# Start-up: four separate buffers for the first adaLN weight loads, and a reordered first normalisation on ScalarE and VectorE

A Trainium2 kernel in raw Bass, reviewed for correctness before it was run.

## The reference

~~~python
import math
import jax, jax.numpy as jnp
from jax import lax
import numpy as np
D_MODEL = 1024
BATCH = 1
SEQ = 512
DEPTH = 2
GRID_W = 64
CTX_LEN = 256
N_EVEN = (DEPTH + 1) // 2
N_ODD = DEPTH // 2
EPS = 1e-6
NA_HEADS = 8
NA_HEAD_DIM = 64
D_A = NA_HEADS * NA_HEAD_DIM
NA_WIN_H_MAX = 8
NA_WIN_W = 16
D_B = 512
CONV_WIDTH = 31
D_IN_AB = 3 * D_A + 2 * D_B
ML_HEADS = 8
ML_QK_DIM = 64
ML_V_DIM = 128
D_CQK = ML_HEADS * ML_QK_DIM
D_CV = ML_HEADS * ML_V_DIM
ML_SHORT_CONV = 5
ML_CHUNK = 128
D_IN_C = 2 * D_CQK + 2 * D_CV + 4 * ML_HEADS
ROPE_BASE = 10000.0
D_FF = ((math.ceil(8 * D_MODEL / 3) + 255) // 256) * 256
kernel_name = 'hybrid_na_conformer_mlstm_dit_block'
def rms_norm(x, g):
    xf = x.astype(jnp.float32)
    y = xf * lax.rsqrt(jnp.mean(xf * xf, axis=-1, keepdims=True) + EPS)
    return (y * g.astype(jnp.float32)).astype(x.dtype)
def layer_norm(x, g, b):
    xf = x.astype(jnp.float32)
    mu = jnp.mean(xf, axis=-1, keepdims=True)
    var = jnp.mean(jnp.square(xf - mu), axis=-1, keepdims=True)
    y = (xf - mu) * lax.rsqrt(var + EPS)
    return (y * g.astype(jnp.float32) + b.astype(jnp.float32)).astype(x.dtype)
def modulate(x, g, shift, scale):
    return rms_norm(x, g) * (1 + scale) + shift
def depthwise_conv(x, w, b):
    width = w.shape[0]
    pad = width // 2
    y = lax.conv_general_dilated(x, w[:, None, :].astype(x.dtype), window_strides=(1,),
                                 padding=[(pad, width - 1 - pad)],
                                 dimension_numbers=('NWC', 'WIO', 'NWC'),
                                 feature_group_count=x.shape[-1])
    return y + b
def rope_1d(xa, pos):
    nf = xa.shape[-1] // 2
    inv = ROPE_BASE ** (-jnp.arange(nf, dtype=jnp.float32) / nf)
    ang = pos.astype(jnp.float32)[:, None] * inv[None, :]
    cos = jnp.cos(ang)[None, :, None, :]
    sin = jnp.sin(ang)[None, :, None, :]
    x1 = xa[..., :nf].astype(jnp.float32)
    x2 = xa[..., nf:].astype(jnp.float32)
    return jnp.concatenate([x1 * cos - x2 * sin, x1 * sin + x2 * cos], axis=-1).astype(xa.dtype)
def axial_rope(x, row_pos, col_pos):
    half = x.shape[-1] // 2
    return jnp.concatenate([rope_1d(x[..., :half], row_pos), rope_1d(x[..., half:], col_pos)], axis=-1)
def swiglu(h, w_gate, w_up, w_down):
    return (jax.nn.silu(h @ w_gate) * (h @ w_up)) @ w_down
def neighbourhood_attention(q, k, v, k_ctx, v_ctx, rpb):
    B, T, H, dh = q.shape
    rows = T // GRID_W
    win_h = min(NA_WIN_H_MAX, rows)
    n_loc = win_h * NA_WIN_W
    qg = q.reshape(B, rows, GRID_W, H, dh)
    kg = k.reshape(B, rows, GRID_W, H, dh)
    vg = v.reshape(B, rows, GRID_W, H, dh)
    col = jnp.arange(GRID_W)
    c0 = jnp.clip(col - NA_WIN_W // 2, 0, GRID_W - NA_WIN_W)
    col_idx = c0[:, None] + jnp.arange(NA_WIN_W)[None, :]
    col_rel = col_idx - col[:, None] + (NA_WIN_W - 1)
    rpb_cols = rpb[:, :, col_rel]
    def row_block(r):
        r0 = jnp.clip(r - win_h // 2, 0, rows - win_h)
        q_r = lax.dynamic_index_in_dim(qg, r, axis=1, keepdims=False)
        k_rows = lax.dynamic_slice_in_dim(kg, r0, win_h, axis=1)
        v_rows = lax.dynamic_slice_in_dim(vg, r0, win_h, axis=1)
        k_win = k_rows[:, :, col_idx]
        v_win = v_rows[:, :, col_idx]
        s_loc = jnp.einsum('bchd,bacwhd->bhcaw', q_r, k_win).astype(jnp.float32)
        row_rel = r0 + jnp.arange(win_h) - r + (NA_WIN_H_MAX - 1)
        bias = jnp.take(rpb_cols, row_rel, axis=1).transpose(0, 2, 1, 3)
        s_loc = (s_loc + bias[None].astype(jnp.float32)).reshape(B, H, GRID_W, n_loc)
        s_ctx = jnp.einsum('bchd,bnhd->bhcn', q_r, k_ctx).astype(jnp.float32)
        p = jax.nn.softmax(jnp.concatenate([s_loc, s_ctx], axis=-1), axis=-1).astype(v.dtype)
        p_loc = p[..., :n_loc].reshape(B, H, GRID_W, win_h, NA_WIN_W)
        p_ctx = p[..., n_loc:]
        return (jnp.einsum('bhcaw,bacwhd->bchd', p_loc, v_win)
                + jnp.einsum('bhcn,bnhd->bchd', p_ctx, v_ctx))
    o = lax.map(row_block, jnp.arange(rows))
    return o.transpose(1, 0, 2, 3, 4).reshape(B, T, H * dh)
def na_conv_mixer(h_lat, h_ctx, w_in, q_g, k_g, rpb, conv_w, conv_b, ln_g, ln_b, w_out, ctx_out):
    def project(h):
        B, T, _ = h.shape
        q, k, v, u, gt = jnp.split(h @ w_in, [D_A, 2 * D_A, 3 * D_A, 3 * D_A + D_B], axis=-1)
        heads = lambda a: a.reshape(B, T, NA_HEADS, NA_HEAD_DIM)
        q = rms_norm(heads(q), q_g) * NA_HEAD_DIM ** -0.5
        k = rms_norm(heads(k), k_g)
        return q, k, heads(v), u * jax.nn.sigmoid(gt)
    def conv_module(glu):
        y = depthwise_conv(glu, conv_w, conv_b)
        return jax.nn.silu(layer_norm(y, ln_g, ln_b))
    qc, kc, vc, glu_c = project(h_ctx)
    ql, kl, vl, glu_l = project(h_lat)
    att_lat = neighbourhood_attention(ql, kl, vl, kc, vc, rpb)
    out_lat = jnp.concatenate([att_lat, conv_module(glu_l)], axis=-1) @ w_out
    out_ctx = None
    if ctx_out:
        B, N = qc.shape[:2]
        s = jnp.einsum('bnhd,bmhd->bhnm', qc, kc).astype(jnp.float32)
        p = jax.nn.softmax(s, axis=-1).astype(vc.dtype)
        att_c = jnp.einsum('bhnm,bmhd->bnhd', p, vc).reshape(B, N, D_A)
        out_ctx = jnp.concatenate([att_c, conv_module(glu_c)], axis=-1) @ w_out
    return out_lat, out_ctx
def mlstm_chunkwise(q, k, v, ig, lf, state, return_h):
    B, H, T, dk = q.shape
    L = min(ML_CHUNK, T)
    nc = T // L
    def chunks(a):
        a = a.astype(jnp.float32).reshape(a.shape[:2] + (nc, L) + a.shape[3:])
        return jnp.moveaxis(a, 2, 0)
    causal = jnp.tril(jnp.ones((L, L), dtype=bool))
    def step(carry, xs):
        S, n, m = carry
        qc, kc, vc, igc, lfc = xs
        b = jnp.cumsum(lfc, axis=-1)
        b_end = b[..., -1]
        w_end = b_end[..., None] - b + igc
        m_new = jnp.maximum(b_end + m, jnp.max(w_end, axis=-1))
        decay = jnp.exp(b_end + m - m_new)
        wk = jnp.exp(w_end - m_new[..., None])
        S_new = decay[..., None, None] * S + jnp.einsum('bhl,bhlk,bhlv->bhkv', wk, kc, vc)
        n_new = decay[..., None] * n + jnp.einsum('bhl,bhlk->bhk', wk, kc)
        if not return_h:
            return (S_new, n_new, m_new), None
        g = b + m[..., None]
        dmat = jnp.where(causal, b[..., :, None] - b[..., None, :] + igc[..., None, :], -jnp.inf)
        m_q = jnp.maximum(g, jnp.max(dmat, axis=-1))
        p = jnp.exp(dmat - m_q[..., None]) * jnp.einsum('bhik,bhjk->bhij', qc, kc)
        inter = jnp.exp(g - m_q)
        num = inter[..., None] * jnp.einsum('bhik,bhkv->bhiv', qc, S) + jnp.einsum('bhij,bhjv->bhiv', p, vc)
        den = inter * jnp.einsum('bhik,bhk->bhi', qc, n) + jnp.sum(p, axis=-1)
        h = num / jnp.maximum(jnp.abs(den), jnp.exp(-m_q))[..., None]
        return (S_new, n_new, m_new), h
    carry, h = lax.scan(step, state, (chunks(q), chunks(k), chunks(v), chunks(ig), chunks(lf)))
    if return_h:
        h = jnp.moveaxis(h, 0, 2).reshape(B, H, T, -1)
    return h, carry
def mlstm_mixer(h_lat, h_ctx, w_in, conv_w, conv_b, gate_b, norm_g, w_out, row_pos, col_pos, ctx_out):
    def project(h, use_rope):
        B, T, _ = h.shape
        qk, v, o, gates = jnp.split(h @ w_in, [2 * D_CQK, 2 * D_CQK + D_CV, 2 * D_CQK + 2 * D_CV], axis=-1)
        qk = jax.nn.silu(depthwise_conv(qk, conv_w, conv_b))
        q, k = jnp.split(qk, 2, axis=-1)
        q = q.reshape(B, T, ML_HEADS, ML_QK_DIM) * ML_QK_DIM ** -0.5
        k = k.reshape(B, T, ML_HEADS, ML_QK_DIM)
        if use_rope:
            q = axial_rope(q, row_pos, col_pos)
            k = axial_rope(k, row_pos, col_pos)
        v = v.reshape(B, T, ML_HEADS, ML_V_DIM)
        heads = lambda a: jnp.transpose(a, (0, 2, 1, 3))
        g = jnp.transpose(gates.astype(jnp.float32) + gate_b.astype(jnp.float32), (0, 2, 1))
        ig_f, ig_b, fg_f, fg_b = jnp.split(g, 4, axis=1)
        return (heads(q), heads(k), heads(v), o, ig_f, ig_b,
                jax.nn.log_sigmoid(fg_f), jax.nn.log_sigmoid(fg_b))
    rev = lambda a: jnp.flip(a, axis=2)
    qc, kc, vc, oc, igf_c, igb_c, lff_c, lfb_c = project(h_ctx, False)
    ql, kl, vl, ol, igf_l, igb_l, lff_l, lfb_l = project(h_lat, True)
    B, H = ql.shape[:2]
    zero = (jnp.zeros((B, H, ML_QK_DIM, ML_V_DIM), jnp.float32),
            jnp.zeros((B, H, ML_QK_DIM), jnp.float32),
            jnp.zeros((B, H), jnp.float32))
    hcf, st_f = mlstm_chunkwise(qc, kc, vc, igf_c, lff_c, zero, ctx_out)
    hcb, st_b = mlstm_chunkwise(rev(qc), rev(kc), rev(vc), rev(igb_c), rev(lfb_c), zero, ctx_out)
    hlf, _ = mlstm_chunkwise(ql, kl, vl, igf_l, lff_l, st_f, True)
    hlb, _ = mlstm_chunkwise(rev(ql), rev(kl), rev(vl), rev(igb_l), rev(lfb_l), st_b, True)
    def finish(h, o):
        Bh, Hh, T, dv = h.shape
        h = rms_norm(jnp.transpose(h, (0, 2, 1, 3)), norm_g.reshape(Hh, dv)).reshape(Bh, T, Hh * dv)
        return (h.astype(o.dtype) * jax.nn.sigmoid(o)) @ w_out
    out_lat = finish(hlf + rev(hlb), ol)
    out_ctx = finish(hcf + rev(hcb), oc) if ctx_out else None
    return out_lat, out_ctx
def setup_inputs(seed: int = 0) -> dict:
    key = jax.random.key(seed)
    ks = iter(jax.random.split(key, 40))
    nrm = lambda shape, s: jax.random.normal(next(ks), shape, jnp.float32) * s
    D = D_MODEL
    inp = {}
    inp['x'] = nrm((BATCH, SEQ, D), 1.0)
    inp['c'] = nrm((BATCH, D), 1.0)
    inp['ctx'] = nrm((BATCH, CTX_LEN, D), 1.0)
    inp['c_ctx'] = nrm((D,), 1.0)
    inp['ada_w'] = nrm((DEPTH, D, 6 * D), 0.5 * D ** -0.5)
    inp['ada_b'] = nrm((DEPTH, 6 * D), 0.02)
    inp['norm_mix_g'] = 1.0 + nrm((DEPTH, D), 0.02)
    inp['norm_ffn_g'] = 1.0 + nrm((DEPTH, D), 0.02)
    inp['ffn_w_gate'] = nrm((DEPTH, D, D_FF), D ** -0.5)
    inp['ffn_w_up'] = nrm((DEPTH, D, D_FF), D ** -0.5)
    inp['ffn_w_down'] = nrm((DEPTH, D_FF, D), D_FF ** -0.5)
    inp['ab_w_in'] = nrm((N_EVEN, D, D_IN_AB), D ** -0.5)
    inp['na_q_norm_g'] = 1.0 + nrm((N_EVEN, NA_HEAD_DIM), 0.02)
    inp['na_k_norm_g'] = 1.0 + nrm((N_EVEN, NA_HEAD_DIM), 0.02)
    inp['na_rpb'] = nrm((N_EVEN, NA_HEADS, 2 * NA_WIN_H_MAX - 1, 2 * NA_WIN_W - 1), 0.1)
    inp['conv_w'] = nrm((N_EVEN, CONV_WIDTH, D_B), CONV_WIDTH ** -0.5)
    inp['conv_b'] = nrm((N_EVEN, D_B), 0.02)
    inp['conv_ln_g'] = 1.0 + nrm((N_EVEN, D_B), 0.02)
    inp['conv_ln_b'] = nrm((N_EVEN, D_B), 0.02)
    inp['ab_w_out'] = nrm((N_EVEN, D_A + D_B, D), (D_A + D_B) ** -0.5)
    inp['ml_w_in'] = nrm((N_ODD, D, D_IN_C), D ** -0.5)
    inp['ml_conv_w'] = nrm((N_ODD, ML_SHORT_CONV, 2 * D_CQK), ML_SHORT_CONV ** -0.5)
    inp['ml_conv_b'] = nrm((N_ODD, 2 * D_CQK), 0.02)
    inp['ml_gate_b'] = jnp.concatenate([nrm((N_ODD, 2 * ML_HEADS), 0.1),
                                        3.0 + nrm((N_ODD, 2 * ML_HEADS), 0.5)], axis=-1)
    inp['ml_norm_g'] = 1.0 + nrm((N_ODD, D_CV), 0.02)
    inp['ml_w_out'] = nrm((N_ODD, D_CV, D), D_CV ** -0.5)
    return inp
def reference(x, c, ctx, c_ctx, ada_w, ada_b, norm_mix_g, norm_ffn_g, ffn_w_gate, ffn_w_up, ffn_w_down,
              ab_w_in, na_q_norm_g, na_k_norm_g, na_rpb, conv_w, conv_b, conv_ln_g, conv_ln_b, ab_w_out,
              ml_w_in, ml_conv_w, ml_conv_b, ml_gate_b, ml_norm_g, ml_w_out):
    T = x.shape[1]
    t = jnp.arange(T)
    row_pos = t // GRID_W
    col_pos = t % GRID_W
    s_lat = jax.nn.silu(c)
    s_ctx = jax.nn.silu(c_ctx)
    for l in range(DEPTH):
        last = l == DEPTH - 1
        j = l // 2
        mod_lat = (s_lat @ ada_w[l] + ada_b[l])[:, None, :]
        mod_ctx = s_ctx @ ada_w[l] + ada_b[l]
        sh1, sc1, g1, sh2, sc2, g2 = jnp.split(mod_lat, 6, axis=-1)
        csh1, csc1, cg1, csh2, csc2, cg2 = jnp.split(mod_ctx, 6, axis=-1)
        h_lat = modulate(x, norm_mix_g[l], sh1, sc1)
        h_ctx = modulate(ctx, norm_mix_g[l], csh1, csc1)
        if l % 2 == 0:
            out_lat, out_ctx = na_conv_mixer(h_lat, h_ctx, ab_w_in[j], na_q_norm_g[j], na_k_norm_g[j], na_rpb[j],
                                             conv_w[j], conv_b[j], conv_ln_g[j], conv_ln_b[j], ab_w_out[j],
                                             not last)
        else:
            out_lat, out_ctx = mlstm_mixer(h_lat, h_ctx, ml_w_in[j], ml_conv_w[j], ml_conv_b[j], ml_gate_b[j],
                                           ml_norm_g[j], ml_w_out[j], row_pos, col_pos, not last)
        x = x + g1 * out_lat
        x = x + g2 * swiglu(modulate(x, norm_ffn_g[l], sh2, sc2), ffn_w_gate[l], ffn_w_up[l], ffn_w_down[l])
        if not last:
            ctx = ctx + cg1 * out_ctx
            ctx = ctx + cg2 * swiglu(modulate(ctx, norm_ffn_g[l], csh2, csc2),
                                     ffn_w_gate[l], ffn_w_up[l], ffn_w_down[l])
    return x
_drawn_inputs = setup_inputs
def setup_inputs(seed=0):
    import zlib
    import numpy as np
    out = dict(_drawn_inputs(seed))
    spreads = {}
    factors = {'norm_mix_g': 8.0,
     'norm_ffn_g': 6.523,
     'na_q_norm_g': 8.0,
     'na_k_norm_g': 8.0,
     'na_rpb': 8.0,
     'conv_b': 8.0,
     'conv_ln_g': 24.254,
     'conv_ln_b': 25.829,
     'ml_conv_b': 64.0,
     'ml_norm_g': 64.0}
    for name, (base, spread) in spreads.items():
        noise = np.random.default_rng([zlib.crc32(name.encode()), seed]).standard_normal(out[name].shape)
        drawn = base * np.exp(spread * noise) if base else spread * noise
        out[name] = __import__('jax').numpy.asarray(drawn.astype(out[name].dtype))
    for name, factor in factors.items():
        out[name] = (out[name] * factor).astype(out[name].dtype)
    return out
~~~

## The kernel before

This version passed the check below.

Parts that the change does not touch are left out, as marked.

~~~python
import concourse.bass as bass
from concourse import mybir
from contextlib import ExitStack
import numpy as np
D = 1024
KT = D // 128
LAT, CTX = 512, 256
T = LAT + CTX
F = 2816
FT = F // 128
GD_END = 20
GROUPS = ((0, 8), (8, 8), (16, 6))
GRID = 64
ROWS = LAT // GRID
WIN = 16
TAPS = 31
MTAPS = 5
EPS = 1e-6
BIG = 1e30
CH = LAT // 128
NC = T // 128
R_V = 0
R_AB = R_V + 4
R_O0 = R_AB + 16
R_F0 = R_O0 + 8
R_ML = R_F0 + 2 * FT + 24
R_GATE = R_ML + 16
R_O1 = R_GATE + 8
R_F1 = R_O1 + 8
NR = R_F1 + 2 * FT + 24
SM = {}
# ... lines 32 to 37 left out
NSM = _at
CN = {}
# ... lines 40 to 44 left out
NCN = _at
LOG_EXP = "natural_log_exp_and_others"
KB_OFF = (0, 64, 192, 320, 448)
VSLOT = {1: 0, 2: 1, 3: 2, 5: 3, 6: 4, 0: 5, 4: 6}
VPIECES = ((1, 64, 128), (2, 192, 128), (3, 320, 128), (5, 512, 128), (6, 640, 128), (0, 0, 64), (4, 448, 64))
# ... lines 50 to 56 left out
AB = tuple((x[0], int(x[1])) for x in "g0 u0 g1 u1 V0 q0 k0 g2 u2 V1 q1 k1 g3 u3 q2 k2 V2 q3 k3 V3".split())
AB_P = {x: p for p, x in enumerate(AB)}
AB_ROWS = tuple(R_V + hp if kind == "V" else R_AB + 4 * hp + "qkug".index(kind) for kind, hp in AB)
PRE = 10
NU = 24
SLOT_K = ((0, 3), (3, 6), (6, 8))
ADA_R = 16
TAIL = 17
# ... lines 65 to 72 left out
ORDER = ((4, 5, 0, 1, 2, 3), (5, 4, 3, 2, 1, 0))
STEP = ((2, 3, 4, 5), (5, 4, 3, 2))
NML = 24
WOVEN = 6
# ... lines 77 to 88 left out
def program(nc, A, out):
    f32, f32r = mybir.dt.float32, mybir.dt.float32r
    ACT, ALU, AX = mybir.ActivationFunctionType, mybir.AluOpType, mybir.AxisListType
    ctx = ExitStack()
    with ctx:
        def sb(name, shape, dt=f32):
            return ctx.enter_context(nc.sbuf_tensor(name, shape, dt))
        def sem(name):
            return ctx.enter_context(nc.semaphore(name))
        X = sb("X", [128, KT, T])
        with nc.sbuf_tensor("h_early", [128, 2, KT * T], f32) as h_early:
            pass
        h_hi, h_lo = sb("h_hi", [128, KT, T], f32r), sb("h_lo", [128, KT, T], f32r)
        with nc.sbuf_tensor("c_early", [128, 2, KT * T], f32) as c_early:
# ... lines 103 to 109 left out
        mod = sb("mod", [128, 96, 2])
        amod = sb("amod", [128, 4, KT, 2])
        sT = sb("sT", [128, KT, 32])
        NSCR = 11200
        scr = sb("scr", [128, NSCR])
        PS = ctx.enter_context(nc.psum_tensor("PS", [128, 8, 512], f32))
        PSf = PS[:, :, :].rearrange("p b n -> p (b n)")
        G = [PSf[:, 0:1024], PSf[:, 1024:2048]]
        x_spill = nc.dram_tensor("x_spill", (128, KT, LAT), f32, kind="Internal").ap()
        def gate_rows(v, at):
            return v[:, at:at + 58].rearrange("p (h s) -> p h s", s=2)[:, 0:29:4]
        def cn(name):
            return const[:, CN[name][0]:CN[name][1]]
        def sm(name, i, n=1):
            return small[:, SM[name][0] + i:SM[name][0] + i + n]
        ident, flip, ones = cn("ident"), cn("flip"), cn("ones")
        Xf = X[:, :, :].rearrange("p k t -> p (k t)")
        def carve(base, at, *shape):
            n = int(np.prod(shape))
            v = base[:, at:at + n]
            if len(shape) == 2:
                v = v.rearrange("p (a b) -> p a b", a=shape[0])
            if len(shape) == 3:
                v = v.rearrange("p (a b c) -> p a b c", a=shape[0], b=shape[1])
            if len(shape) == 4:
                v = v.rearrange("p (a b c d) -> p a b c d", a=shape[0], b=shape[1], c=shape[2])
            return v, at + n
        ring, at = carve(scr, 0, 2, T)
        ring0 = adaw[:, :, :].rearrange("p a n -> p (a n)")[:, 0:2 * T].rearrange("p (a n) -> p a n", a=2)
        nacc, at = carve(scr, 9216, T)
        nrs, at = carve(scr, at, T)
        assert at <= NSCR
        sg, at = carve(scr, 0, T)
        ftmp, at = carve(scr, at, T)
        adaf, at = carve(scr, 2048, 4, 1024)
        adr_f, at = carve(scr, at, 512)
        adr_0 = scr[:, 8192:9216].rearrange("p (a n) -> p a n", a=2)
        SPAN = LAT + CTX + 30
        glu0, at = carve(Xf, 0, SPAN + 30)
        glu1, at = carve(Xf, at, SPAN + 30)
        braw, at = carve(Xf, at, ROWS, 8, 32)
        vT, at = carve(Xf, at, T)
        adr_m, at = carve(Xf, at, 256)
        sq, at = carve(Xf, at, T)
        assert at <= KT * T
        glus = (glu0, glu1)
        c_up, c_dn = c_early[:, 0, 4 * T:8 * T], c_early[:, 1, 4 * T:8 * T]
        convy012, at = carve(c_dn, 0, 3, SPAN)
        dg, at = carve(c_dn, at, 2, 2, 128)
        assert at <= 4 * T
        bx1, at = carve(c_up, 0, 448 + 512 + 448)
        sgm, at = carve(c_up, at, T)
        convy3, _ = carve(c_up, 4 * T - SPAN, SPAN)
        assert at <= 4 * T - SPAN
        convy = [convy012[:, 0], convy012[:, 1], convy012[:, 2], convy3]
        Vt, at = carve(scr, 0, 7, 512)
        bx0, at = carve(scr, at, 448 + 512 + 448)
        bx = (bx0, bx1)
        qBs, at = carve(scr, at, 2, T)
        kBs, at = carve(scr, at, 2, T)
        Pb, at = carve(scr, at, 2, 2, 512)
        PTs, at = carve(scr, at, 2, 512)
        atmp, at = carve(scr, at, 16)
        assert at <= NSCR, at
        BX = (0, 448, 960)
        lnt, at = carve(h_early[:, 0], 0, 4, T)
        lnm, at = carve(h_early[:, 0], at, T)
        lno, _ = carve(h_early[:, 1], 0, 2, T)
        hsum, at = carve(Xf, 0, CH, 8, 128)
        qkr, at = carve(Xf, at, 2, 2, LAT)
        assert at <= KT * T
        m_up, m_dn = c_early[:, 0], c_early[:, 1]
        vaug_0, at = carve(m_up, 0, 2, NC, 129)
        Sst_0, at = carve(m_up, at, 2, 6, 129)
# ... lines 184 to 234 left out
        s_xp = [sem(f"x_part{i}_loaded") for i in range(4)]
        s_ada0 = [sem(f"ada_first{i}_loaded") for i in range(4)]
        s_adl = [sem("ada0_loaded"), sem("ada1_loaded")]
        s_adf = [sem(f"ada_ffn{i}_loaded") for i in range(4)]
        s_sT, s_adm, s_mod, s_amod = sem("cond_ready"), sem("ada_product_done"), sem("mod_ready"), sem("amod_ready")
        s_sz, s_adr, s_ads = sem("cond_zeroed"), sem("ada_rows_copied"), sem("ada_sums_done")
        s_nsq, s_nss, s_nrs = sem("norm_square_ready"), sem("norm_sum_done"), sem("norm_rstd_ready")
        s_nln, s_nu, s_nacc = sem("norm_log_ready"), sem("norm_scaled_ready"), sem("norm_squares_added")
        s_nhi, s_h = sem("norm_hi_ready"), sem("h_ready")
        s_hhi, s_hid = sem("hidden_hi_ready"), sem("hidden_ready")
        s_braw, s_vX, s_v = sem("bias_loaded"), sem("v_transposed"), sem("v_ready")
        s_zero, s_bx, s_pool = sem("zeroed"), sem("bias_masked"), sem("pool_step")
        s_sq, s_ss, s_ln, s_rs = sem("qk_square"), sem("qk_sum"), sem("qk_log"), sem("qk_rstd")
        s_S, s_neg, s_E, s_Pn = sem("scores_ready"), sem("neg_max_ready"), sem("exp_ready"), sem("probs_ready")
        s_mx = sem("max_ready")
        s_Tr, s_PT, s_O, s_ahi, s_alo = (sem("probs_transposed"), sem("probsT_ready"), sem("attn_done"),
                                         sem("attn_hi_ready"), sem("attn_lo_ready"))
        s_conv = sem("conv_step")
        s_sc, s_sg = sem("qk_scaled"), sem("gate_sigmoid")
        s_lns, s_lnp, s_lna, s_lnd, s_cat = sem("ln_stat_done"), sem("ln_act"), sem("ln_rstd"), sem("ln_step"), sem("cat_ready")
        s_q8, s_eps, s_xpart = sem("gain_scaled"), sem("eps_set"), sem("x_latent_updated")
        s_rel = sem('relu_done')
        s_PTa, s_rr = sem("probsT_full_ready"), sem("rsum_inverse")
        s_spill, s_back = sem("x_spilled"), sem("x_back")
        s_gw, s_wgh, s_wgl, s_g1, s_g2 = sem("gatew_loaded"), sem("gatew_hi"), sem("gatew_lo"), sem("gate_pe"), sem("gate_dve")
        s_g3, s_fn = sem("gate_act"), sem("forget_negated")
        s_pad, s_mcv, s_sil, s_rot, s_rope = sem("padded"), sem("mconv_step"), sem("silu_ready"), sem("rot_done"), sem("rope_step")
        s_kT, s_kw, s_vt1, s_vtp, s_va = sem("k_transposed"), sem("kw_ready"), sem("vt_ready"), sem("vt_transposed"), sem("vaug_ready")
        s_su, s_st = sem("update_done"), sem("state_step")
        s_kq, s_rs2, s_R, s_E2, s_ib, s_qi = (sem("kq_done"), sem("rsel_ready"), sem("R_done"), sem("E_ready"),
                                              sem("inter_ready"), sem("qi_ready"))
        s_km, s_Pm, s_num, s_den, s_hs, s_ha = (sem("kqm_ready"), sem("pm_ready"), sem("num_done"), sem("den_step"),
                                                sem("head_out"), sem("head_sum"))
        s_rn, s_rna, s_hn = sem("rms_act"), sem("rms_dve"), sem("head_normed")
        s_hT, s_og, s_otmp, s_ohi, s_ocat = (sem("headT_done"), sem("o_sigmoid"), sem("o_tmp"), sem("o_hi"), sem("ocat_ready"))
        s_out = sem("out_stored")
        block = ctx.enter_context(nc.Block())
        NORM_T = (T, T, T, LAT)
        def norm_cols(w):
            return ((0, 0, LAT), (1, LAT, T)) if NORM_T[w] == T else ((0, 0, LAT),)
        @block.sync
        def _(sp):
            trig = CN["cos"][0]
            scr_w = scr[:, 0:8192].rearrange("p (a n) -> p a n", a=8)
            sp.dma_start(small[:], A["small"]).then_inc(s_small, 16)
            for i in range(4):
                sp.dma_start(X[:, 2 * i:2 * i + 2], A["xT"][:, 2 * i:2 * i + 2]).then_inc(s_xp[i], 16)
            sp.dma_start(const[:, 0:trig], A["const"][:, 0:trig]).then_inc(s_const, 16)
            for i in range(4):
                if i >= 2:
                    sp.wait_ge(s_adm, 4 * (i - 1))
                for c in range(2):
                    to = 4 * (i % 2) + 2 * c
                    src = A["ada"][8 * c + 2 * i:8 * c + 2 * i + 2].rearrange("a p n -> p a n")
                    sp.dma_start(scr_w[:, to:to + 2], src).then_inc(s_ada0[i], 16)
                if i == 0:
                    for r in range(2):
                        sp.dma_start(raw[:, r], A["w"][AB_ROWS[r]]).then_inc(s_raw[r], 16)
            sp.dma_start(const[:, trig:NCN], A["const"][:, trig:NCN]).then_inc(s_const, 16)
            for p in range(2, 20):
                sp.wait_ge(s_lo, p - 1)
                sp.dma_start(raw[:, p % 2], A["w"][AB_ROWS[p]]).then_inc(s_raw[p % 2], 16)
            with sp.Fori(10, NR // 2) as i:
                r = sp.snap(2 * i)
                for j in range(2):
                    src = A["w"][bass.ds(sp.snap(r + j), 1)].rearrange("a p n -> p (a n)")
                    sp.wait_ge(s_lo, r + (j - 1))
                    sp.dma_start(raw[:, j], src).then_inc(s_raw[j], 16)
        @block.gpsimd
        def _(pool):
            pool.wait_ge(s_h, 8)
            for v in (glu0, glu1, bx0, bx1):
                nc.gpsimd.memset(v, 0.0).then_inc(s_zero, 1)
            for c in range(16):
                src = bass.AP(A["rpb"].tensor, 7 * 384 + 7 * 48 + 15 - c, [[384, 8], [-48, 64], [1, 32]])
                pool.dma_start(braw[8 * c:8 * c + 8].rearrange("p a h k -> p (a h) k"), src).then_inc(s_braw, 16)
            pool.wait_ge(s_braw, 256)
            pool.wait_ge(s_zero, 4)
            def masks(hp):
                if hp:
                    pool.wait_ge(s_mx, 8 * hp)
                for h in range(2):
                    H, b = 2 * hp + h, bx[h]
                    for kind, first, k0, k1, kb0, kn, keep in (
                            (0, 256, 8, 16, 8, 8, "low"), (0, 320, 16, 24, 16, 16, None), (0, 320, 24, 32, 16, 16, "high"),
                            (1, 256, 0, 16, 0, 16, "low"), (1, 384, 16, 32, 16, 16, "high"),
                            (2, 256, 0, 8, 0, 16, "low"), (2, 256, 8, 16, 0, 16, None), (2, 384, 16, 24, 16, 8, "high")):
                        dst = b[:, BX[kind] + first:BX[kind] + first + 8 * kn].rearrange("p (a k) -> p a k", a=8)
                        dst = dst[:, :, k0 - kb0:k1 - kb0]
                        src = braw[:, :, H, k0:k1]
                        if keep is None:
# ... lines 326 to 344 left out
            for n in range(16):
                hp, h, d = unit_of(n)
                H = 2 * hp + h
# ... lines 348 to 354 left out
        def split_hi(act, half, j, first=False):
# ... lines 356 to 358 left out
            nc.scalar.activation(w_hi[:, j], raw[:, j].rearrange("p (k n) -> p k n", k=KT), ACT.Copy).then_inc(s_hi, 1)
        def split_lo(dve, half, j):
            dve.wait_ge(s_hi, 2 * half + (j + 1))
            nc.vector.tensor_tensor(w_lo[:, j], raw[:, j].rearrange("p (k n) -> p k n", k=KT),
# ... lines 363 to 376 left out
        BOTH = ((0, LAT), (LAT, T))
        ONLY = ((0, LAT),)
        SSA = PSf[:, 2048:2048 + T]
        SSB = PSf[:, 3072:3072 + T]
        SSR = PSf[:, 1024:1024 + T]
# ... lines 382 to 389 left out
        OT = [PS[:, 6 if U < TAIL or U == NU - 1 else 2 + U % 2, 0:128] for U in range(NU)]
        ADP = [PSf[:, (4 + n % 2) * 512 + 8 * n:(4 + n % 2) * 512 + 8 * n + 8] for n in range(4)]
        ADM = PS[:, 7, 0:4]
        ADQ = PSf[:, 5 * 512:5 * 512 + 8]
        LAY_COLS = (BOTH, ONLY)
# ... lines 395 to 400 left out
        SSN = (SSA, SSB, SSB, SSB)
        HT = [PS[:, 2 + o % 4, :] for o in range(8)]
        ALLG = PS[:, 6, 0:192].rearrange("p (x a h) -> p x a h", x=2 * NC, a=2)
        SH1, SC1, G1, SH2, SC2, G2 = (8 * i for i in range(6))
        NORM_SH = (SH1, SH2, 48 + SH1, 48 + SH2)
        NORM_SC = (SC1, SC2, 48 + SC1, 48 + SC2)
        XUP = {1: R_O0 + 8, 2: R_ML, 3: R_O1 + 8}
# ... lines 408 to 433 left out
        def _(act):
            def ada_load(a):
                if a >= 18:
                    act.wait_ge(s_adm, a - 1)
                act.dma_start(adaw[:, a % 2], A["ada"][a]).then_inc(s_adl[a % 2], 16)
            def norm_square(w, k):
# ... lines 440 to 444 left out
            def norm_rstd(w):
# ... lines 446 to 449 left out
                nc.scalar.activation(nrs[:, 0:cols], nrs[:, 0:cols], ACT.Exp, scale=-0.5).then_inc(s_nrs, 1)
            def norm_hi(w, k):
                act.wait_ge(s_nu, 8 * w + k + 1)
                for n, (s, a, b) in enumerate(norm_cols(w)):
# ... lines 454 to 460 left out
            def ffn(layer):
                cols = NORM_T[2 * layer]  if layer == 0 else LAT
                R = R_F0 if layer == 0 else R_F1
# ... lines 464 to 471 left out
                def ada_next(na):
                    for q in range(4):
                        src = A["ada"][bass.ds(value(act, na + q), 1)].rearrange("a p n -> p (a n)")
                        if q == 0:
                            act.wait_ge(s_adm, na)
                        act.dma_start(adaf[:, q], src).then_inc(s_adf[q], 16)
                def ada_copy(na):
                    act.wait_ge(s_adm, na + 4)
                    nc.scalar.activation(adr_f, PS[:, 4], ACT.Copy).then_inc(s_adr, 1)
                for g, (f0, nf) in enumerate(GROUPS):
# ... lines 482 to 517 left out
                            split_hi(act, half + 1, 0)
                        if last:
                            split_hi(act, (NR - 2) // 2, 1)
                    R += 8
            def out_proj(layer):
                R = R_O0 if layer == 0 else R_O1
                w = 1 + 2 * layer
                nc.scalar.preload_act_table_set(LOG_EXP)
                for o in range(8):
                    if o:
                        split_hi(act, (R + o + 1) // 2, (R + o + 1) % 2)
                    if o == 7:
                        split_hi(act, (R + 9) // 2, 1)
                    x_updated(w, o)
                norm_rstd(w)
                act.wait_ge(s_mod, (20, 32)[layer])
                for k in range(KT):
                    norm_hi(w, k)
                nc.scalar.preload_act_table(ACT.Silu)
            act.wait_ge(s_small, 16)
            act.wait_ge(s_sz, 1)
            nc.scalar.activation(sT[:, :, 0:2], sm("c", 0, 16).rearrange("p (k s) -> p k s", s=2), ACT.Silu).then_inc(s_sT, 1)
            nc.scalar.preload_act_table_set(LOG_EXP)
            act.wait_ge(s_eps, 1)
            for k in range(KT):
                act.wait_ge(s_xp[k // 2], 16)
                norm_square(0, k)
            norm_rstd(0)
            for n in range(4):
                act.wait_ge(s_adm, 4 * n + 4)
                if n >= 2:
                    act.wait_ge(s_ads, n - 1)
                nc.scalar.activation(adr_0[:, n % 2], PS[:, 6 + n % 2], ACT.Copy).then_inc(s_adr, 1)
                if n == 0:
                    split_hi(act, 0, 0, first=True)
                    split_hi(act, 0, 1, first=True)
                if n:
                    act.wait_ge(s_mod, n)
                    norm_hi(0, 2 * n - 2)
                    norm_hi(0, 2 * n - 1)
            act.wait_ge(s_mod, 4)
            norm_hi(0, 6)
            norm_hi(0, 7)
            def split_next(p):
                split_hi(act, p // 2, p % 2)
            def v_out(i):
                p = AB_P["V", i]
                evicting(act, p)
                if i:
                    act.wait_ge(s_vX, i)
                g = ab_dst(p)
                gr = g[:, 0:LAT].rearrange("p (a c) -> p a c", a=ROWS)
                nc.scalar.activation(vT[:, 0:64].rearrange("p (a c) -> p a c", a=8), gr[:, :, 0:8], ACT.Copy)
                for b in range(3):
                    nc.scalar.activation(vT[:, 64 + 128 * b:192 + 128 * b].rearrange("p (a c) -> p a c", a=8),
                                         gr[:, :, 8 + 16 * b:24 + 16 * b], ACT.Copy)
                nc.scalar.activation(vT[:, 448:512].rearrange("p (a c) -> p a c", a=8), gr[:, :, 56:64], ACT.Copy)
                nc.scalar.activation(vT[:, LAT:T], g[:, LAT:T], ACT.Copy).then_inc(s_gf[p % 2], 1)
            def q_out(p, hp):
                g, qB = ab_dst(p), qBs[:, hp % 2]
                evicting(act, p)
                if hp >= 2:
                    act.wait_ge(s_S, 6 * hp - 6)
                nc.scalar.activation(qB[:, 0:LAT].rearrange("p (c a) -> p a c", a=ROWS),
                                     g[:, 0:LAT].rearrange("p (a c) -> p a c", a=ROWS), ACT.Copy)
                nc.scalar.activation(qB[:, LAT:T], g[:, LAT:T], ACT.Copy).then_inc(s_gf[p % 2], 1)
            def k_out(p, hp):
                g, kB = ab_dst(p), kBs[:, hp % 2]
                gr = g[:, 0:LAT].rearrange("p (a c) -> p a c", a=ROWS)
                evicting(act, p)
                if hp >= 2:
                    act.wait_ge(s_S, 6 * hp - 6)
                for b, n in enumerate((8, 16, 16, 16, 8)):
                    c0 = (0, 8, 24, 40, 56)[b]
                    nc.scalar.activation(kB[:, KB_OFF[b]:KB_OFF[b] + 8 * n].rearrange("p (a c) -> p a c", a=ROWS),
                                         gr[:, :, c0:c0 + n], ACT.Copy)
                nc.scalar.activation(kB[:, LAT:T], g[:, LAT:T], ACT.Copy).then_inc(s_gf[p % 2], 1)
            def qk_square(p, m):
                src = (qBs, kBs)[m % 2][:, m // 2 % 2]
# ... lines 597 to 650 left out
            def ada_rows_out(r):
                act.wait_ge(s_adm, 16 + 2 * r + 2)
                if r:
                    act.wait_ge(s_ads, 4 + r)
# ... lines 655 to 738 left out
            norm_rstd(2)
            act.wait_ge(s_mod, 24)
            for k in range(KT):
                norm_hi(2, k)
            def ml_split(i):
                split_hi(act, (R_ML + i) // 2, i % 2)
# ... lines 745 to 900 left out
        def _(dve):
            V = nc.vector
# ... lines 903 to 929 left out
            def mod_add(a, n, src):
                b = small[:, SM["ada_b"][0]:SM["ada_b"][1]]
                V.tensor_tensor(mod[:, a:a + n], src, b[:, a:a + n, None].to_broadcast([128, n, 2]), ALU.add)\
                    .then_inc(s_mod, 1)
            def gain(w, g):
                V.scalar_tensor_tensor(out=amod[:, w], in0=mod[:, NORM_SC[w]:NORM_SC[w] + 8], scalar=1.0,
# ... lines 936 to 945 left out
            def ffn(layer):
                cols = T if layer == 0 else LAT
                segs = norm_cols(2 * layer + 1) if layer == 0 else ((0, 0, LAT),)
                R = R_F0 if layer == 0 else R_F1
                def hidden(half, i, n):
                    split_lo(dve, half + 1, 0)
                    dve.wait_ge(s_gf[0], half + 1)
                    dve.wait_ge(s_gemm, 2 * half + 2)
# ... lines 954 to 958 left out
                def ada_mods(a, rnd):
                    dve.wait_ge(s_ads, rnd + 1)
                    b = small[:, SM["ada_b"][0]:SM["ada_b"][1]]
                    V.tensor_tensor(mod[:, bass.ds(a, 4)], ADQ.rearrange("p (a s) -> p a s", s=2),
                                    b[:, bass.ds(a, 4)][:, :, None].to_broadcast([128, 4, 2]), ALU.add)\
                        .then_inc(s_mod, 1)
                for g, (f0, nf) in enumerate(GROUPS):
                    if g == 0:
                        hidden(R // 2, 0, layer * FT)
                    with dve.Fori(1 if g == 0 else 0, nf) as i:
                        half = dve.snap(i + R // 2)
                        n = dve.snap(i + layer * FT + f0)
                        split_lo(dve, half, 1)
                        hidden(half, i, n)
                    R += 2 * nf
                    if layer == 0 and g == 2:
                        for o in range(8):
                            split_lo(dve, (R + o + 1) // 2, (R + o + 1) % 2)
                            residual((R + o) // 2, o % 2, o, 48 * layer + G2, segs)
                            if o == 0:
                                dve.wait_ge(s_mod, 24)
                                gain(2, sm("mix_g", 8, 8))
                            if o == 4:
# ... lines 982 to 984 left out
                            if o == 7:
                                split_lo(dve, (R + 9) // 2, 1)
                            if o % 2:
                                ada_mods(78 + 2 * o, 28 + o // 2)
                            if 0 < o < 7:
                                norm_add(2, o)
                    else:
                        last = 1 if (layer == 1 and g == 2) else 0
                        with dve.Fori(0, 4 - last) as i:
                            half = dve.snap(i + R // 2)
                            o = dve.snap(2 * i)
                            split_lo(dve, half, 1)
                            residual(half, 0, o, 48 * layer + G2, segs)
                            split_lo(dve, half + 1, 0)
                            residual(half, 1, o + 1, 48 * layer + G2, segs)
                            if layer == 0:
                                ada_mods(dve.snap(4 * i + (48 + 16 * g)), dve.snap(i + (20 + 4 * g)))
                        if last:
                            half = (NR - 2) // 2
                            split_lo(dve, half, 1)
                            residual(half, 0, 6, 48 * layer + G2, segs)
                            residual(half, 1, 7, 48 * layer + G2, segs)
                    R += 8
            def out_proj(layer, segs):
                R = R_O0 if layer == 0 else R_O1
                w = 1 + 2 * layer
                for o in range(8):
                    if o:
                        split_lo(dve, (R + o + 1) // 2, (R + o + 1) % 2)
                    residual((R + o) // 2, o % 2, o, 48 * layer + G1, segs)
                    if 0 < o < 7:
                        norm_add(w, o)
                split_lo(dve, (R + 9) // 2, 1)
            V.memset(sT[:], 0.0).then_inc(s_sz, 1)
            V.memset(eps[:], EPS).then_inc(s_eps, 1)
            dve.wait_ge(s_small, 16)
            V.tensor_scalar(qg8[:], sm("q_g", 0), 0.125, None, ALU.mult).then_inc(s_q8, 1)
            for k in range(1, 7):
                norm_add(0, k)
            pairs = mod[:, 0:16].rearrange("p (c k) s -> p c k s", c=2)
            bias = small[:, SM["ada_b"][0]:SM["ada_b"][0] + 16].rearrange("p (c k) -> p c k", c=2)
            for n in range(4):
                ks2 = slice(2 * n, 2 * n + 2)
                dve.wait_ge(s_ads, n + 1)
                V.tensor_tensor(pairs[:, :, ks2], ADP[n].rearrange("p (c k s) -> p c k s", c=2, k=2),
                                bias[:, :, ks2, None].to_broadcast([128, 2, 2, 2]), ALU.add).then_inc(s_mod, 1)
                dve.wait_ge(s_mod, n + 1)
                V.scalar_tensor_tensor(out=amod[:, 0, ks2], in0=mod[:, SC1 + 2 * n:SC1 + 2 * n + 2], scalar=1.0,
                                       in1=sm("mix_g", 2 * n, 2)[:, :, None].to_broadcast([128, 2, 2]),
                                       op0=ALU.add, op1=ALU.mult).then_inc(s_amod, 1)
                if n == 0:
                    split_lo(dve, 0, 0)
                    split_lo(dve, 0, 1)
                    dve.wait_ge(s_nss, 1)
                    dve.wait_ge(s_nrs, 1)
                dve.wait_ge(s_amod, n + 1)
                norm_scaled(0, 2 * n)
                norm_scaled(0, 2 * n + 1)
                norm_lo(0, 2 * n)
                norm_lo(0, 2 * n + 1)
            def split_rest(p):
                split_lo(dve, p // 2, p % 2)
            def v_in(i):
                at = v_base(i)
                dve.wait_ge(s_vX, i + 1)
                V.tensor_copy(Vt[:, 0:5, 128 * i:128 * i + 128],
                              PSf[:, at:at + 640].rearrange("p (b f) -> p b f", b=5)).then_inc(s_v, 1)
                V.tensor_copy(Vt[0:64, 5:7, 128 * i:128 * i + 128],
                              PSf[0:64, at + 640:at + 896].rearrange("p (b f) -> p b f", b=2)).then_inc(s_v, 1)
            cs = [0]
            def conv_steps(n):
                for _ in range(n):
                    i, j = cs[0] // TAPS, cs[0] % TAPS
                    y, src, w = convy[i], glus[i % 2][:, j:j + SPAN], sm("conv_w", TAPS * i + j)
                    if j:
                        dve.wait_ge(s_conv, cs[0])
                        V.scalar_tensor_tensor(out=y, in0=src, scalar=w, in1=y, op0=ALU.mult, op1=ALU.add)\
                            .then_inc(s_conv, 1)
                    else:
                        evicted(dve, AB_P["u", i])
                        V.tensor_scalar(y, src, w, sm("conv_b", i), ALU.mult, ALU.add).then_inc(s_conv, 1)
                    cs[0] += 1
            def glu_out(p, i):
                g, dst = ab_dst(p), glus[i % 2]
                evicting(dve, p)
                dve.wait_ge(s_sg, i + 1)
                if i >= 2:
                    assert cs[0] >= TAPS * (i - 1)
                    dve.wait_ge(s_conv, TAPS * (i - 1))
                V.tensor_tensor(dst[:, 15:15 + LAT], g[:, 0:LAT], sgm[:, 0:LAT], ALU.mult)
                V.tensor_tensor(dst[:, 557:557 + CTX], g[:, LAT:T], sgm[:, LAT:T], ALU.mult).then_inc(s_gf[p % 2], 1)
            def qk_scale(m):
                dst, gn = (qBs, kBs)[m % 2][:, m // 2 % 2], (qg8[:], sm("k_g", 0))[m % 2]
                dve.wait_ge(s_rs, m + 1)
                V.scalar_tensor_tensor(out=dst, in0=dst, scalar=gn, in1=sq, op0=ALU.mult, op1=ALU.mult).then_inc(s_sc, 1)
# ... lines 1080 to 1142 left out
            TAPS_AT = 6 * (5,) + 5 * (6,) + 4 * (5,)
# ... lines 1144 to 1182 left out
            assert cs[0] == 4 * TAPS, cs[0]
            dve.wait_ge(s_mod, 20)
            gain(1, sm("ffn_g", 0, 8))
            dve.wait_ge(s_amod, 5)
# ... lines 1187 to 1195 left out
            norm(2)
            dve.wait_ge(s_mod, 32)
            gain(3, sm("ffn_g", 8, 8))
            g2 = [0]
# ... lines 1200 to 1209 left out
            def ml_split(i):
                split_lo(dve, (R_ML + i) // 2, i % 2)
            def short_conv(hp, x, j0=0, j1=MTAPS):
                pad, y, n = ((qpad, qs, LAT), (kpad, ks, LAT + 4 + CTX))[x]
# ... lines 1214 to 1246 left out
            def states(hp, d):
# ... lines 1248 to 1250 left out
                S = Sst[hp % 2]
# ... lines 1252 to 1278 left out
            def finish(n):
                hp, h, d = unit_of(n)
                H = 2 * hp + h
# ... lines 1282 to 1420 left out
        def _(pe):
            MM = nc.tensor.matmul
# ... lines 1423 to 1430 left out
            def first_pair(w, half, cols, k0=0, k1=KT):
# ... lines 1432 to 1439 left out
                for k, j in steps:
# ... lines 1441 to 1445 left out
                    if k == KT - 1:
                        last.then_inc(s_gemm, 1)
            def ada_row(w, bank, q):
                for k in range(KT):
                    g = 32 * (k % 4)
                    last = MM(PS[g:g + 32, bank, 128 * q:128 * q + 128], sT[:, k], w[:, 128 * k:128 * k + 128],
                              start=(k < 4), stop=(k >= 4))
                last.then_inc(s_adm, 1)
            def ada_sums(adr, dst, nq=4):
                for q in range(nq):
                    last = MM(dst[:, 2 * q:2 * q + 2], adr[:, 128 * q:128 * q + 128], cn("fold"), start=True, stop=True)
                last.then_inc(s_ads, 1)
            def ffn(layer):
                cols = LAY_COLS[layer]
                R = R_F0 if layer == 0 else R_F1
                first_pair(1 + 2 * layer, R // 2, (cols, cols))
                for g, (f0, nf) in enumerate(GROUPS):
# ... lines 1463 to 1469 left out
                    with pe.Fori(0, 4) as i:
                        half = pe.snap(i + R // 2)
                        na = pe.snap(i + 4 * g)
                        for j in range(2):
                            product(pe, half, j, c_hi, c_lo, cols, nf, hid)
                            if layer == 0 and j == 0:
                                pe.wait_ge(s_adr, na + 20)
                                for q in range(4):
                                    pe.wait_ge(s_adf[q], 16 * na + 16)
                                    ada_row(adaf[:, q], 4, q)
                            elif layer == 0:
                                pe.wait_ge(s_adr, na + 21)
                                pe.wait_ge(s_mod, na + 20)
                                ada_sums(adr_f, ADQ)
                    R += 8
            def cat_pair():
                pe.wait_ge(s_lo, R_O0 + 2)
                pe.wait_ge(s_lnd, 8)
                pe.wait_ge(s_lna, 1)
                pe.wait_ge(s_mod, 20)
                pe.wait_ge(s_alo, NU - 1)
                steps = [(k, j) for k in range(6) for j in range(2)] + [(k, j) for j in range(2) for k in (6, 7)]
# ... lines 1492 to 1496 left out
                    for n, (x, m) in enumerate(((w_hi, c_hi), (w_hi, c_lo), (w_lo, c_hi))):
                        for a, b in BOTH:
                            last = MM(G[j][:, a:b], x[:, j, k], m[:, k, a:b],
                                      start=(k == 0 and n == 0), stop=(k == KT - 1 and n == 2))
                    if k == KT - 1:
                        last.then_inc(s_gemm, 1)
            def gate_pair():
                pe.wait_ge(s_lo, R_O1 + 2)
                pe.wait_ge(s_gf[0], R_O1 // 2)
                pe.wait_ge(s_gf[1], R_O1 // 2)
                steps = [(k, j) for k in range(6) for j in range(2)] + [(k, j) for j in range(2) for k in (6, 7)]
                for k, j in steps:
                    pe.wait_ge(s_ocat, k + 1)
                    for n, (x, m) in enumerate(((w_hi, c_hi), (w_hi, c_lo), (w_lo, c_hi))):
                        last = MM(G[j][:, 0:LAT], x[:, j, k], m[:, k, 0:LAT], start=(k == 0 and n == 0),
                                  stop=(k == KT - 1 and n == 2))
                    if k == KT - 1:
                        last.then_inc(s_gemm, 1)
            def out_proj(layer):
                R = R_O0 if layer == 0 else R_O1
                if layer == 0:
                    cat_pair()
                else:
                    gate_pair()
                with pe.Fori(1, 4) as i:
                    half = pe.snap(i + R // 2)
                    for j in range(2):
                        product(pe, half, j, c_hi, c_lo, LAY_COLS[layer])
            pe.wait_ge(s_sT, 1)
            pe.wait_ge(s_const, 16)
            norm_sum(0)
            for n in range(4):
                pe.wait_ge(s_ada0[n], 32)
                if n >= 2:
                    pe.wait_ge(s_adr, n - 1)
                for q in range(4):
                    ada_row(scr[:, 1024 * (4 * (n % 2) + q):1024 * (4 * (n % 2) + q) + 1024], 6 + n % 2, q)
                if n == 0:
                    pe.wait_ge(s_nln, 1)
                if n >= 2:
                    pe.wait_ge(s_mod, n - 1)
                pe.wait_ge(s_adr, n + 1)
                ada_sums(adr_0[:, n % 2], ADP[n])
                if n:
                    first_pair(0, 0, (BOTH, BOTH), 2 * n - 2, 2 * n)
            first_pair(0, 0, (BOTH, BOTH), 6, 8)
            def ab_product(p, k0=0, k1=KT):
                dst = ab_dst(p)
                if k0 == 0:
                    pe.wait_ge(s_lo, p + 1)
                    if p >= 3:
                        evicted(pe, p - 3 if p < PRE else p - 1)
                for k in range(k0, k1):
                    for n, (w, m) in enumerate(((w_hi, h_hi), (w_hi, h_lo), (w_lo, h_hi))):
                        for a, b in BOTH:
                            last = MM(dst[:, a:b], w[:, p % 2, k], m[:, k, a:b],
                                      start=(k == 0 and n == 0), stop=(k == KT - 1 and n == 2))
                if k1 == KT:
                    last.then_inc(s_gemm, 1)
            def qk_sum(m):
                pe.wait_ge(s_sq, m + 1)
                for a, b in BOTH:
                    last = MM((SSA if m < 2 else SSR)[:, a:b], cn("pair"), sq[:, a:b], start=True, stop=True)
                last.then_inc(s_ss, 1)
            def scores(U):
                hp, t = U // 6, U % 6
                q, k = qBs[:, hp % 2], kBs[:, hp % 2]
                if t == 0:
                    pe.wait_ge(s_sc, 2 * hp + 2)
                if U:
                    if (U - 1) % 6 < 4:
                        pe.wait_ge(s_mx, biased_count(U - 1))
                    else:
# ... lines 1570 to 1579 left out
            def transpose_probs(U):
                for h in (1, 0):
                    if U and h:
                        pe.wait_ge(s_PT, U)
                        pe.wait_ge(s_mod, 3 + min(U, ADA_R + 1))
                    elif U and U <= TAIL:
                        pe.wait_ge(s_alo, U)
# ... lines 1587 to 1618 left out
            for U in range(NU):
# ... lines 1620 to 1655 left out
                if U < ADA_R:
# ... lines 1657 to 1660 left out
                    for a in (16 + 2 * U, 17 + 2 * U):
                        pe.wait_ge(s_adl[a % 2], 16 * ((a - 16) // 2) + 16)
                        ada_row(adaw[:, a % 2], 3, 2 + a % 2)
                part = slot_part(2 * U + 1)
                if part:
# ... lines 1666 to 1696 left out
            pe.wait_ge(s_gf[1], R_ML // 2)
            pe.wait_ge(s_mod, 32)
            for k in range(KT - 2):
                pe.wait_ge(s_h, 16 + k + 1)
# ... lines 1701 to 1874 left out
def _chunks(w, tiles):
    K, N = w.shape
# ... lines 1877 to 1937 left out
def kernel(**inputs):
# ... lines 1939 to 1942 left out
    for name, v in _layout(inputs).items():
        a = np.ascontiguousarray(v)
        arrays[f"in_{name}"] = a
        A[name] = nc.dram_tensor(f"in_{name}", a.shape, mybir.dt.from_np(a.dtype), kind="ExternalInput").ap()
    out = nc.dram_tensor("out_x", (128, KT, LAT), mybir.dt.float32, kind="ExternalOutput").ap()
# ... lines 1948 to 1952 left out
~~~

## The change

The first sixteen adaLN weight rows used to stream through two halves of `scr`, so the third and fourth loads had to wait for TensorE to finish the first two. The change gives each load its own buffer, two in `scr` and two in the still idle `c_early`, so the sync engine can issue every start-up load at once. ScalarE now runs `norm_hi` for a pair of k-tiles in the trip that produced their modulation. VectorE scales the first pair before it splits the first weights, so the first normalised tiles arrive earlier.

~~~diff
--- before.py
+++ after.py
@@ -142,8 +142,10 @@
         sg, at = carve(scr, 0, T)
         ftmp, at = carve(scr, at, T)
         adaf, at = carve(scr, 2048, 4, 1024)
         adr_f, at = carve(scr, at, 512)
+        ada_w0 = [scr[:, 0:4096], scr[:, 4096:8192], c_early[:, 0, 0:4096], c_early[:, 1, 0:4096]]
+        ada_w0 = [v.rearrange("p (a n) -> p a n", a=4) for v in ada_w0]
         adr_0 = scr[:, 8192:9216].rearrange("p (a n) -> p a n", a=2)
         SPAN = LAT + CTX + 30
         glu0, at = carve(Xf, 0, SPAN + 30)
         glu1, at = carve(Xf, at, SPAN + 30)
@@ -274,20 +276,16 @@
             return ((0, 0, LAT), (1, LAT, T)) if NORM_T[w] == T else ((0, 0, LAT),)
         @block.sync
         def _(sp):
             trig = CN["cos"][0]
-            scr_w = scr[:, 0:8192].rearrange("p (a n) -> p a n", a=8)
             sp.dma_start(small[:], A["small"]).then_inc(s_small, 16)
             for i in range(4):
                 sp.dma_start(X[:, 2 * i:2 * i + 2], A["xT"][:, 2 * i:2 * i + 2]).then_inc(s_xp[i], 16)
             sp.dma_start(const[:, 0:trig], A["const"][:, 0:trig]).then_inc(s_const, 16)
             for i in range(4):
-                if i >= 2:
-                    sp.wait_ge(s_adm, 4 * (i - 1))
                 for c in range(2):
-                    to = 4 * (i % 2) + 2 * c
                     src = A["ada"][8 * c + 2 * i:8 * c + 2 * i + 2].rearrange("a p n -> p a n")
-                    sp.dma_start(scr_w[:, to:to + 2], src).then_inc(s_ada0[i], 16)
+                    sp.dma_start(ada_w0[i][:, 2 * c:2 * c + 2], src).then_inc(s_ada0[i], 16)
                 if i == 0:
                     for r in range(2):
                         sp.dma_start(raw[:, r], A["w"][AB_ROWS[r]]).then_inc(s_raw[r], 16)
             sp.dma_start(const[:, trig:NCN], A["const"][:, trig:NCN]).then_inc(s_const, 16)
@@ -550,15 +548,11 @@
                 nc.scalar.activation(adr_0[:, n % 2], PS[:, 6 + n % 2], ACT.Copy).then_inc(s_adr, 1)
                 if n == 0:
                     split_hi(act, 0, 0, first=True)
                     split_hi(act, 0, 1, first=True)
-                if n:
-                    act.wait_ge(s_mod, n)
-                    norm_hi(0, 2 * n - 2)
-                    norm_hi(0, 2 * n - 1)
-            act.wait_ge(s_mod, 4)
-            norm_hi(0, 6)
-            norm_hi(0, 7)
+                act.wait_ge(s_mod, n + 1)
+                norm_hi(0, 2 * n)
+                norm_hi(0, 2 * n + 1)
             def split_next(p):
                 split_hi(act, p // 2, p % 2)
             def v_out(i):
                 p = AB_P["V", i]
@@ -1032,15 +1026,16 @@
                 V.scalar_tensor_tensor(out=amod[:, 0, ks2], in0=mod[:, SC1 + 2 * n:SC1 + 2 * n + 2], scalar=1.0,
                                        in1=sm("mix_g", 2 * n, 2)[:, :, None].to_broadcast([128, 2, 2]),
                                        op0=ALU.add, op1=ALU.mult).then_inc(s_amod, 1)
                 if n == 0:
-                    split_lo(dve, 0, 0)
-                    split_lo(dve, 0, 1)
                     dve.wait_ge(s_nss, 1)
                     dve.wait_ge(s_nrs, 1)
                 dve.wait_ge(s_amod, n + 1)
                 norm_scaled(0, 2 * n)
                 norm_scaled(0, 2 * n + 1)
+                if n == 0:
+                    split_lo(dve, 0, 0)
+                    split_lo(dve, 0, 1)
                 norm_lo(0, 2 * n)
                 norm_lo(0, 2 * n + 1)
             def split_rest(p):
                 split_lo(dve, p // 2, p % 2)
@@ -1529,9 +1524,9 @@
                 pe.wait_ge(s_ada0[n], 32)
                 if n >= 2:
                     pe.wait_ge(s_adr, n - 1)
                 for q in range(4):
-                    ada_row(scr[:, 1024 * (4 * (n % 2) + q):1024 * (4 * (n % 2) + q) + 1024], 6 + n % 2, q)
+                    ada_row(ada_w0[n][:, q], 6 + n % 2, q)
                 if n == 0:
                     pe.wait_ge(s_nln, 1)
                 if n >= 2:
                     pe.wait_ge(s_mod, n - 1)
~~~

## The check

The check is the build for the chip, then a run in the instruction-level simulator with its race detector on. The run must end, and the outputs must be finite and agree with the reference within bounds. The ways it can end:

A. it passes
B. a data race: two accesses to the same memory (SBUF, PSUM or DRAM) that nothing orders, a PSUM bank conflict among them
C. a semaphore race: a wait that different increments can meet, or an increment or clear that is not ordered with a wait and can change what the wait sees
D. deadlock or hang: instructions wait on each other for ever, whether the build finds the cycle, the simulator stops, or the run times out
E. NaN or inf turns up in an output or on the way
F. wrong values: finite, but they differ from the reference by more than the check allows
G. a read of memory that was never written or still holds another tile's data, or an access out of bounds
H. the build refuses the kernel: no space, an operand or instruction that the hardware rules do not allow, or a check of the builder such as low-precision accumulation
I. the chip stops the program with an error

## The review, before the run

**New buffers.** `ada_w0[0]` and `ada_w0[1]` are `scr` 0:4096 and 4096:8192, below `adr_0` at 8192, `nacc` at 9216 and `nrs` after it. `ada_w0[2]` and `ada_w0[3]` are columns 0:4096 of the two `c_early` halves, each 8·768 = 6144 wide, so they are in bounds. Each DMA fills two 1024-wide rows, and `ada_row(ada_w0[n][:, q], ...)` takes them in the old order: SC rows follow SH rows at `2 * c`.

**Later users of those bytes.** `bx1` starts at column 3072 of half 0 and overlaps `ada_w0[2]`. Its memset follows `pool.wait_ge(s_h, 8)`, and the eighth `norm_lo` depends on `s_ads` 4 and so on all sixteen `ada_row` products. `convy[0]` and part of `convy[1]` overlap `ada_w0[3]`. They are written after the `u` product, which needs the whole of h. `sgm` (4480 up), `convy3` (5346 up) and `dg` (5466 up) lie outside. Safe.

**Deadlock over the new order.** In trip n ScalarE copies the rows (`s_adr` n+1), then waits for `s_mod` n+1 and `s_nu`. VectorE supplies these after `s_ads` n+1, which TensorE gives after `s_adr` n+1, already incremented. names one need too few: TensorE's `first_pair(…, 2 * n - 2, 2 * n)` needs only the previous trip's `norm_lo` and, at n = 1, its `split_lo`. In trip 0 both `split_hi` come before `norm_hi` on ScalarE, so the moved `split_lo` finds `s_hi`. No cycle.

**PSUM.** Banks 6 and 7 are still guarded by `pe.wait_ge(s_adr, n - 1)`, and `ADP` by `s_nln` and `pe.wait_ge(s_mod, n - 1)`. `adr_0` is still guarded by `s_ads` n−1. Unchanged.

**Semaphores of the loads.** Each `s_ada0[i]` receives 2·16 and is waited at 32, the full sum. `s_xp` has one semaphore per load. The second load on `s_raw[0]` still follows `sp.wait_ge(s_lo, p - 1)`.

**`s_const` deserves the least trust.** Two DMAs increment it by 16: `const[:, 0:trig]` before the ada loop and `const[:, trig:NCN]` after it. TensorE runs `pe.wait_ge(s_const, 16)` and takes that as proof that the first part (`ones`, `fold`, `ident`) has landed.

In the old code the second increment could not come early. At i = 3 the sync engine waited for `s_adm` 8, and TensorE increments `s_adm` only after it has passed `pe.wait_ge(s_const, 16)`. That wait looked like buffer protection, but it also ordered the two uses of `s_const`.

The change deletes it. From `small` to the second `const` load, the sync stream now has no wait at all. Both const DMAs can be in flight together, and the wait for 16 can be met by the first, by the second or by a mixture. The Trainium skill's DMA page says completion is not FIFO per issuing engine, and that two in-flight DMAs on one semaphore can fill each other's count. Being issued later on the same queue is therefore no ordering. No other shown line orders the second increment after TensorE's wait.

A race detector that checks waits against unordered increments should report this near the start. In a normal simulated order the first DMA probably lands first, so the values alone might be right. A separate semaphore for the second const part, with its later wait moved to match, would remove the problem.

**Numerics and shapes.** No arithmetic or operand changes. The matmuls still take fp32 views, since `c_early` is declared f32.

Chances: A 14%, B 6%, C 74%, D 2%, E 1%, F 1%, G 1%, H 1%, I 0%.

Forecast: C

## The result

The version failed with a semaphore race.

~~~text
SemaphoreRace: PE (I-4825) waits for semaphore $109 const_loaded >= 16, which can be met by SP (I-57) (incremented it to 16) and also by SP (I-68) (incremented it to 32): on hardware the wait may pass after either.
~~~

## The repair

A later version passed the same check. Against the failing version:

~~~diff
--- before.py
+++ after.py
@@ -228,18 +228,19 @@
         grows = scr[:, 9216:9824]
         cmrow, dM, nrow = grows[0:48, 0:256], grows[0:48, 256:352], grows[0:48, 352:608].rearrange("p (d n) -> p d n", d=2)
         eps, qg8 = sb("eps", [128, 1]), sb("qg8", [128, 1])
         wg_raw = scr[:, 6656:6912]
         wg_hi, wg_lo = (v[:, 6, 0:256].rearrange("p (k n) -> p k n", k=KT) for v in (c_hi, c_lo))
         s_raw = [sem("raw0_loaded"), sem("raw1_loaded")]
         s_hi, s_lo, s_gemm = sem("w_hi_ready"), sem("w_lo_ready"), sem("product_done")
         s_gf = [sem("psum0_free"), sem("psum1_free")]
         s_small, s_x, s_const = sem("small_loaded"), sem("x_loaded"), sem("const_loaded")
+        s_trig = sem("trig_loaded")
         s_xp = [sem(f"x_part{i}_loaded") for i in range(4)]
         s_ada0 = [sem(f"ada_first{i}_loaded") for i in range(4)]
         s_adl = [sem("ada0_loaded"), sem("ada1_loaded")]
         s_adf = [sem(f"ada_ffn{i}_loaded") for i in range(4)]
         s_sT, s_adm, s_mod, s_amod = sem("cond_ready"), sem("ada_product_done"), sem("mod_ready"), sem("amod_ready")
         s_sz, s_adr, s_ads = sem("cond_zeroed"), sem("ada_rows_copied"), sem("ada_sums_done")
         s_nsq, s_nss, s_nrs = sem("norm_square_ready"), sem("norm_sum_done"), sem("norm_rstd_ready")
         s_nln, s_nu, s_nacc = sem("norm_log_ready"), sem("norm_scaled_ready"), sem("norm_squares_added")
         s_nhi, s_h = sem("norm_hi_ready"), sem("h_ready")
@@ -282,19 +283,19 @@
                 sp.dma_start(X[:, 2 * i:2 * i + 2], A["xT"][:, 2 * i:2 * i + 2]).then_inc(s_xp[i], 16)
             sp.dma_start(const[:, 0:trig], A["const"][:, 0:trig]).then_inc(s_const, 16)
             for i in range(4):
                 for c in range(2):
                     src = A["ada"][8 * c + 2 * i:8 * c + 2 * i + 2].rearrange("a p n -> p a n")
                     sp.dma_start(ada_w0[i][:, 2 * c:2 * c + 2], src).then_inc(s_ada0[i], 16)
                 if i == 0:
                     for r in range(2):
                         sp.dma_start(raw[:, r], A["w"][AB_ROWS[r]]).then_inc(s_raw[r], 16)
-            sp.dma_start(const[:, trig:NCN], A["const"][:, trig:NCN]).then_inc(s_const, 16)
+            sp.dma_start(const[:, trig:NCN], A["const"][:, trig:NCN]).then_inc(s_trig, 16)
             for p in range(2, 20):
                 sp.wait_ge(s_lo, p - 1)
                 sp.dma_start(raw[:, p % 2], A["w"][AB_ROWS[p]]).then_inc(s_raw[p % 2], 16)
             with sp.Fori(10, NR // 2) as i:
                 r = sp.snap(2 * i)
                 for j in range(2):
                     src = A["w"][bass.ds(sp.snap(r + j), 1)].rearrange("a p n -> p (a n)")
                     sp.wait_ge(s_lo, r + (j - 1))
                     sp.dma_start(raw[:, j], src).then_inc(s_raw[j], 16)
~~~

## Which parts matter

Each of these was run through the same check:

- only the part of the repair at lines 237 to 237 (from `s_xp = [sem(f"x_part{i}_loaded") for i in range(4)]`) of the failing version: failed with a semaphore race, as before

## Why

**The lines.** The sync stream loads `const` in two pieces and signals both on one semaphore: `sp.dma_start(const[:, 0:trig], A["const"][:, 0:trig]).then_inc(s_const, 16)` before the ada loop, and `sp.dma_start(const[:, trig:NCN], A["const"][:, trig:NCN]).then_inc(s_const, 16)` after it. TensorE runs `pe.wait_ge(s_const, 16)` and takes the first piece as landed.

**Why the old version was ordered.** The ada loop held `if i >= 2:` and `sp.wait_ge(s_adm, 4 * (i - 1))`, so 4 at i = 2 and 8 at i = 3. TensorE increments `s_adm` only in `ada_row`, which comes after its `s_const` wait. The sync engine therefore could not issue the second `const` load until TensorE had passed that wait. The wait at i = 2 already gives this order, and the one at i = 3 repeats it.

**What the change removed.** The four new buffers `ada_w0` need no reuse guard, so both `s_adm` waits were deleted. As buffer protection they were indeed no longer needed. Their second effect was lost with them. The sync stream now issues every load from `small` to the second `const` piece without a wait.

**The message.** Between the two `const` loads the stream issues eight ada loads (four trips of two) and two `raw` loads, ten in all. The second `const` load is then the eleventh instruction after the first, which matches I-57 and I-68 in the report. They bring `const_loaded` to 16 and to 32. The wait for 16 can be met after either, and nothing orders I-68 after it.

**The repair.** The line that cures the fault is the second `const` load, changed to `.then_inc(s_trig, 16)`. `s_const` then receives a single increment of 16, and only the first piece can meet the wait. For this wait it is a cure and not a silencing: the wait again means that the first piece has landed, and the start-up loads stay free of waits.

The declaration `s_trig = sem("trig_loaded")` is needed only so that the name exists. The run with that part alone failed with the same semaphore race, so it removes nothing by itself. The changed load without the declaration was not run, but it would name an undefined semaphore. The repair has no other changed line.

**Not settled.** The repair adds no wait on `s_trig`. Since `s_const` now stops at 16 and the repaired version passed, no wait that runs can ask `s_const` for 32. The failing version could not name `s_trig` and the repair adds no wait on it, so no wait in the repaired version asks for the completion of the second piece. What orders the readers of the columns from `trig` on after their load is not visible in the printed code. The check accepted it, but no shown line explains it. Restoring a single `s_adm` wait before the second `const` load, in place of the new semaphore, should also restore the order; not run.

## On a chip

Yes, harm is possible. The Trainium skill's page "DMA: Bandwidth & Descriptors" says that up to 16 DMA engines each add to the count as they finish, and that a second DMA on the same semaphore can fill the count while part of the first has not landed; TensorE could then read stale `const` columns such as `fold` and give wrong values without an error. How often that would happen here is not shown: the first load is issued well ahead of the second, and no chip run is given. The repaired version is not shown to be safe on a chip for the second piece either: the same page gives the completion semaphore as the ordering to rely on, and nothing waits on `s_trig`. A wait for `s_trig` 16 before the first reader of those columns would give that order; not run.

## The review in hindsight

The forecast was right, and the deciding step was to ask what else the deleted wait ordered: "That wait looked like buffer protection, but it also ordered the two uses of `s_const`." Listing the increments of `s_const` against the wait for 16, and then finding no wait left in the sync stream between the two loads, gave the tool's report almost in full.

Two details were loose. The review credited the old order to the wait at i = 3, although the wait for 4 at i = 2 was already enough.

It also proposed a separate semaphore "with its later wait moved to match", which assumes that some wait for the second piece exists. None is printed, and the repair that passed moves none. The review should have marked that wait as unseen and asked what orders the readers of the second `const` piece.

## What to carry to other kernels

When a wait is deleted because the buffer it guarded is no longer shared, list everything it ordered, including later increments by the same engine. For every semaphore with more than one increment, check that each increment past a waited value is ordered after that wait, or after the increments it counts, so that it cannot meet the wait in their place. Two DMAs issued one after the other on one queue do not give that order, so loads that may be in flight together and are waited for separately need separate semaphores; loads that share one while they may be in flight together, like the two on each `s_ada0[i]`, must be waited for at the full sum. When a load gets its own semaphore, check that its readers wait on it.
